# Bidirectional RWKV and retention token mixing with gated output projections

A Trainium2 kernel in Tile, and a series of changes to it. Each change is traced through the code, then its result is given.

The kernel normalises and modulates the input into high and low parts `self.uh` and `self.ul`, then phase1a projects them and stores the operands of each of eight head pairs in DRAM scratch. In phase1b, `rwkv` inverts chunk matrices and runs the recurrent chains of each pair in both directions, while `fill` draws projection matmuls from `self.work` to occupy TensorE. `chain_lat` collects a pair's output in the single-slot tile `oT`, and `rwkv_norm` later normalises it per 64-channel head with sums taken by a matmul against `self.ones`. Phase2 runs retention and the output projections. Tile orders reads and writes by the tiles they touch, and `pin` adds edges that fix the order of the chain and filler matmuls.

## The inputs

The reference program's inputs, by name, type and shape:

~~~text
x: float32 [1, 1024, 1024]
c: float32 [1, 1024]
ctx: float32 [1, 256, 1024]
c_ctx: float32 [1024]
norm_w: float32 [1, 1024]
ada_w: float32 [1, 1024, 3072]
ada_b: float32 [1, 3072]
w_in: float32 [1, 1024, 12544]
a_conv: float32 [1, 3, 3072]
a_w_up: float32 [1, 2, 64, 1024]
a_w0: float32 [1, 2, 1024]
a_a_up: float32 [1, 2, 64, 1024]
a_a0: float32 [1, 2, 1024]
a_k_k: float32 [1, 1024]
a_k_a: float32 [1, 1024]
a_r_k: float32 [1, 16, 64]
a_ln_w: float32 [1, 1024]
a_ln_b: float32 [1, 1024]
a_w_out: float32 [1, 1024, 1024]
r_decay: float32 [1, 2, 4]
r_ln_w: float32 [1, 2048]
r_ln_b: float32 [1, 2048]
r_w_out: float32 [1, 2048, 1024]
w_out: float32 [1, 1024, 1024]
final_norm_w: float32 [1024]
~~~

## The kernel

This version passes the check below. Parts that the changes do not touch are left out, as marked.

~~~python
import math
from contextlib import ExitStack
import numpy as np
import concourse.bass as bass
from concourse import mybir
F32 = mybir.dt.float32
F32R = mybir.dt.float32r
AF = mybir.ActivationFunctionType
ALU = mybir.AluOpType
PSUM = bass.MemoryType.PSUM
DRAM = bass.MemoryType.DRAM
P = 128
D = 1024
KT = 8
CTX = 256
LAT = 1024
T = CTX + LAT
NPAIR = 8
C = 64
NU = T // C
NCU = CTX // C
RH = 4
NORM_EPS = 1e-6
A_GN_EPS = 64e-5
R_GN_EPS = 1e-5
L2_EPS = 1e-12
CDEC = math.exp(-0.5)
EARLY = 6
LAG = 2
RES = 2
TAIL = 0
HEAD_FILL = 28.0
URGENT = 3000
PV_C, PV_CC, PV_NW, PV_AB, PV_CV, PV_W0, PV_A0 = 0, 8, 16, 24, 48, 120, 136
PV_KK, PV_KA, PV_RK, PV_LW, PV_LB, PV_RLW, PV_RLB = 152, 160, 168, 176, 184, 192, 208
NPV = 224
BLOCKS = ((0, 256), (256, 512), (768, 512))
LBLOCKS = BLOCKS[1:]
def constants():
    f = np.float32
    ident = np.eye(P, dtype=f)
    ones_bd = np.kron(np.eye(2), np.ones((64, 64))).astype(f)
    s = np.arange(64)
    strict = (s[:, None] < s[None, :]).astype(f)
    incl = (s[:, None] <= s[None, :]).astype(f)
    mask = np.concatenate([np.concatenate([0.5 * incl, incl], 0), np.concatenate([incl, 0.5 * incl], 0),
                           np.concatenate([strict, strict], 0),
                           np.repeat([0.5, 1.0], 64)[:, None], np.repeat([1.0, 0.5], 64)[:, None]], 1).astype(f)
    eye32 = np.broadcast_to(np.eye(32, dtype=f).reshape(1, 1024), (P, 1024))
    freqs = 10000.0 ** (-np.arange(64, dtype=np.float64) / 64)
    fr = np.concatenate([freqs, freqs])
    sg = np.concatenate([np.ones(64), -np.ones(64)])
    rope = np.concatenate([
        np.cos(fr[:, None] * np.arange(16)), np.sin(fr[:, None] * np.arange(16)) * sg[:, None],
# ... lines 55 to 58 left out
    dist = np.concatenate([np.maximum(i - j, 0), np.maximum(j - i, 0), i >= j, j >= i], 1)
    iot = np.broadcast_to(np.concatenate([np.arange(P) + 1, P - np.arange(P)]), (P, 2 * P))
    kdec = np.stack([P - 1 - np.arange(P), np.arange(P)], 1)
    return {
        "k_ident": ident, "k_ones": ones_bd, "k_mask": mask,
        "k_eye32": eye32,
# ... lines 65 to 72 left out
    def tiles(w):
        k, n = w.shape
        return w.reshape(k // P, P, n // P, P).transpose(2, 1, 0, 3)
# ... lines 76 to 91 left out
class Kern:
    def __init__(self, nc, tc, ins, out):
        self.nc, self.tc, self.ins, self.out = nc, tc, ins, out
        self.n = 0
        self.dbg = {}
        self.early = EARLY
    def nm(self, s):
        self.n += 1
        return f"{s}_{self.n}"
    def run(self, upto=9):
        nc, tc, ins = self.nc, self.tc, self.ins
        with ExitStack() as ctx:
            cp = ctx.enter_context(tc.tile_pool(name="const", bufs=1))
            dp = ctx.enter_context(tc.tile_pool(name="scratch", bufs=1, space=DRAM))
            self.cp, self.dp = cp, dp
            def const(name, shape, src):
                t = cp.tile(shape, F32, name=name)
                nc.sync.dma_start(t, src)
                return t
            self.pv = const("pv", [P, NPV], ins["pv"])
            self.ident = const("ident", [P, P], ins["k_ident"])
            self.ones = const("ones", [P, P], ins["k_ones"])
            self.mask = const("mask", [P, 3 * C + 2], ins["k_mask"])
            self.ph = cp.tile([P, NPV], F32, name="ph")
            nc.gpsimd.tensor_scalar(self.ph, self.pv, 0.5, None, op0=ALU.mult)
            self.pc = cp.tile([P, NPAIR, 2, NU], F32, name="pc")
            self.eps = cp.tile([P, 4], F32, name="eps")
            for i, e in enumerate((NORM_EPS, A_GN_EPS, R_GN_EPS, L2_EPS)):
                nc.gpsimd.memset(self.eps[:, i:i + 1], e)
            dr = lambda name, shape: dp.tile(shape, F32, name=name)
            self.kcD = dr("kcD", [NPAIR, 2, P, CTX])
            self.krD = dr("krD", [NPAIR, 2, P, 2, 16 * C])
            self.bkD = dr("bkD", [NPAIR, 2, P, NU, 2 * C])
            self.vtD = dr("vtD", [NPAIR, 2, 2, C, NU, C])
            self.scD = dr("scD", [NPAIR, P, 2, C])
            self.gD = dr("gD", [NPAIR, P, LAT])
            self.bonD = dr("bonD", [NPAIR, P, LAT])
            self.oD = dr("oD", [NPAIR, P, LAT])
            self.qD = dr("qD", [RH, P, 2, LAT])
            self.kD = dr("kD", [RH, P, 2, T])
            self.vD = dr("vD", [RH, T, 512])
            self.grD = dr("grD", [16, P, LAT])
            self.maD = dr("maD", [8, P, LAT])
            self.mbD = dr("mbD", [8, P, LAT])
            self.orD = dr("orD", [16, P, LAT])
            with ExitStack() as c1:
                up = c1.enter_context(tc.tile_pool(name="u", bufs=1))
                self.uh = [up.tile([P, T], F32R, name=f"uh{k}") for k in range(KT)]
                self.ul = [up.tile([P, T], F32R, name=f"ul{k}") for k in range(KT)]
                with tc.tile_pool(name="w1a", bufs=2) as wp:
                    self.phase0()
                    if upto >= 1:
                        self.phase1a(wp)
                if upto >= 2:
                    self.phase1b()
            if upto >= 4:
                self.phase2()
            if hasattr(self, "dump"):
                self.dump()
    def split(self, hi, lo, src, eng=None):
        nc = self.nc
        nc.scalar.copy(hi, src)
        (eng or nc.vector).tensor_tensor(lo, src, hi.bitcast(F32), op=ALU.subtract)
    def phase0(self):
        nc, tc, ins, pv = self.nc, self.tc, self.ins, self.pv
        with tc.tile_pool(name="p0", bufs=1) as p0, tc.tile_pool(name="p0x", bufs=3) as px, \
                tc.tile_pool(name="p0ps", bufs=2, space=PSUM) as pt, \
                tc.tile_pool(name="p0pa", bufs=1, space=PSUM) as pa:
            xnt = p0.tile([P, KT, T], F32, name="xnt")
            ss = p0.tile([P, 10], F32, name="ss")
            sil = p0.tile([P, KT, 2], F32, name="sil")
            sgm = p0.tile([P, 16], F32, name="sgm")
# ... lines 164 to 169 left out
            for t in range(10):
                xt = px.tile([P, D], F32, tag="x", name=f"x{t}", bufs=10)
                nc.sync.dma_start(xt, ins["x"][t * P:(t + 1) * P, :])
                xs.append(xt)
            pr = pa.tile([P, 512], F32, name="ada_ps")
            for k in range(KT):
                aw = px.tile([P, 2 * D], F32, tag="aw", name=f"aw{k}", bufs=2)
# ... lines 177 to 184 left out
            for t in range(10):
                nc.vector.tensor_scalar(xs[t], xs[t], ss[:, t:t + 1], None, op0=ALU.mult)
                for hh in range(2):
                    tp = pt.tile([P, 4, P], F32, tag="tp", name=f"tp{t}{hh}")
# ... lines 189 to 191 left out
            adr = px.tile([2, 4, 512], F32, tag="aw", name="adr", bufs=2)
            for q in range(4):
                nc.scalar.copy(adr[:, q, :], pr[32 * q:32 * q + 2, :])
            mp = pa.tile([P, 16, 2], F32, name="mod_ps")
# ... lines 196 to 198 left out
            mod = p0.tile([P, 16, 2], F32, name="mod")
            ab = pv[:, PV_AB:PV_AB + 16].rearrange("p (k o) -> p k o", o=1).broadcast_to([P, 16, 2])
            nc.vector.tensor_tensor(mod, mp, ab, op=ALU.add)
            amul = p0.tile([P, 8, 2], F32, name="amul")
# ... lines 203 to 213 left out
    def load_w(self, ct, pool):
        nc = self.nc
        raw = pool.tile([P, KT, P], F32, tag="wraw", name=f"wr{ct}", bufs=1)
        nc.sync.dma_start(raw, self.ins["w_in"][ct])
        hi = pool.tile([P, KT, P], F32R, tag="whi", name=f"wh{ct}", bufs=2)
        lo = pool.tile([P, KT, P], F32R, tag="wlo", name=f"wl{ct}", bufs=2)
        self.split(hi, lo, raw)
        return hi, lo
    def gemm(self, ct, blocks, pool, ps, evac):
        nc = self.nc
        hi, lo = self.load_w(ct, pool)
        for (t0, n) in blocks:
            acc = ps.tile([P, 512], F32, tag="gm", name=self.nm("gm"))
            for k in range(KT):
                nc.tensor.matmul(acc[:, :n], hi[:, k, :], self.uh[k][:, t0:t0 + n], start=(k == 0), stop=False)
                nc.tensor.matmul(acc[:, :n], hi[:, k, :], self.ul[k][:, t0:t0 + n], start=False, stop=False)
                nc.tensor.matmul(acc[:, :n], lo[:, k, :], self.uh[k][:, t0:t0 + n], start=False, stop=(k == KT - 1))
            evac(t0, n, acc[:, :n])
    def phase1a(self, wp):
        nc, tc, ins, pv = self.nc, self.tc, self.ins, self.pv
        with ExitStack() as c:
            l1 = c.enter_context(tc.tile_pool(name="lora", bufs=1, reuse_waits="tile"))
            self.sa = c.enter_context(tc.tile_pool(name="sta", bufs=1, reuse_waits="tile"))
            gps = c.enter_context(tc.tile_pool(name="gps1", bufs=4, space=PSUM, reuse_waits="tile"))
            self.aps = c.enter_context(tc.tile_pool(name="aps", bufs=3, space=PSUM, reuse_waits="tile"))
            self.tps = c.enter_context(tc.tile_pool(name="tps", bufs=1, space=PSUM, reuse_waits="tile"))
            self.scanm = l1.tile([P, NU // 2 * (C + 1)], F32, name="scanm")
            nc.gpsimd.memset(self.scanm, 1.0)
            nc.gpsimd.memset(self.scanm.rearrange("p (u j) -> p u j", j=C + 1)[:, :, 0:1], 0.0)
            self.rope = l1.tile([P, 320], F32, name="rope")
            nc.sync.dma_start(self.rope, ins["k_rope"])
            self.l1 = l1
            self.lx = [[l1.tile([P, T], F32R, name=f"lx{w}{d}") for d in range(2)] for w in range(2)]
# ... lines 247 to 268 left out
            def spread():
                calls[0] += 1
                while fill and total - len(fill) < (total - RES) * calls[0] // (6 * NPAIR):
                    fill.pop()()
# ... lines 273 to 279 left out
    def slot(self, name, dt=F32):
        t = self.sa.tile([P, NU * (C + 1)], dt, tag="s", name=self.nm(name), bufs=10)
        return t
    def conv_proj(self, ct, wi, lat_only, wp, gps, name):
        nc, pv = self.nc, self.pv
        xp = self.slot("xp")
# ... lines 286 to 300 left out
    def stage_a(self, p, wp, gps, bonus):
        nc, pv = self.nc, self.pv
        col = lambda base: pv[:, base + p:base + p + 1]
        ur = self.l1.tile([P, 2, 2, P], F32, tag="ur", name=self.nm("ur"))
        nc.sync.dma_start(ur, self.ins["lup"][p])
        uh = self.l1.tile([P, 2, 2, P], F32R, tag="uph", name=self.nm("uph"), bufs=2)
        ul = self.l1.tile([64, 2, 2, P], F32R, tag="upl", name=self.nm("upl"), bufs=2)
# ... lines 308 to 316 left out
        for (t0, n) in BLOCKS:
            a = self.aps.tile([P, 512], F32, tag="a", name=self.nm("ssk"))
# ... lines 319 to 325 left out
        for d in range(2):
# ... lines 327 to 332 left out
            for q in range(0, 10, 4):
                m = min(4, 10 - q)
                tp = self.tps.tile([P, 512], F32, tag="t", name=self.nm("vtp"))
# ... lines 336 to 352 left out
        def bonus():
            bon = self.slot("bon")
            for b in range(2):
                a = self.aps.tile([P, 512], F32, tag="a", name=self.nm("bon"))
                nc.tensor.matmul(a, self.ones, kds[:, CTX + 512 * b:CTX + 512 * b + 512], start=True, stop=True)
                nc.vector.scalar_tensor_tensor(bon[:, 512 * b:512 * b + 512], a, 0.5, vc[:, CTX + 512 * b:CTX + 512 * b + 512],
                                               op0=ALU.mult, op1=ALU.mult)
            nc.gpsimd.dma_start(self.bonD[p], bon[:, :LAT])
        return bonus
    def lora(self, z, w, d, t0, n):
        (uh, ul), x = self.up, self.lx[w][d]
        self.nc.tensor.matmul(z, uh[:, w, d, :], x[:, t0:t0 + n], start=True, stop=False)
        self.nc.tensor.matmul(z, ul[:, w, d, :], x[0:64, t0:t0 + n], start=False, stop=True)
    def stage_a_dir(self, p, d, kc, kk, rc, kds):
# ... lines 367 to 377 left out
        for (t0, n) in BLOCKS:
            z = self.aps.tile([P, 512], F32, tag="a", name=self.nm("z"))
# ... lines 380 to 387 left out
            za = self.aps.tile([P, 512], F32, tag="a", name=self.nm("za"))
# ... lines 389 to 403 left out
        bk = self.sa.tile([P, NU, 2 * C], F32, tag="bk", name=self.nm("bk"), bufs=1)
        segs = ((0, NU),) if d == 0 else ((0, NCU), (NCU, NU))
        def rv(t, u0, u1):
            v = c64(t)[:, u0:u1, :]
            return v if d == 0 else v[:, ::-1, ::-1]
        for (u0, u1) in segs:
            for src, s0, s1 in ((av, 0, C), (kd, C, 0)):
                x, y = rv(src, u0, u1), c64(pi)[:, u0:u1, :]
                nc.vector.tensor_tensor(bk[0:64, u0:u1, s0:s0 + C], x[0:64], y[0:64], op=ALU.mult)
                nc.gpsimd.tensor_tensor(bk[64:128, u0:u1, s1:s1 + C], x[64:128], y[64:128], op=ALU.mult)
        nc.gpsimd.dma_start(self.bkD[p, d], bk)
        kr = self.sa.tile([P, 2, 16 * C], F32, tag="bk", name=self.nm("kr"), bufs=1)
# ... lines 416 to 419 left out
        nc.vector.tensor_tensor(kr4[:, 0], pe3[:, NCU:, 0:C], rv(kk, NCU, NU), op=ALU.mult)
        r3 = rc[:, :LAT].rearrange("p (u j) -> p u j", j=C)
        if d == 1:
            r3 = r3[:, ::-1, ::-1]
# ... lines 424 to 426 left out
        if kds is not None:
            nc.vector.tensor_tensor(kd[:, CTX:T], kd[:, CTX:T], kds[:, CTX:T], op=ALU.add)
        return kd
    def mm(self, *a, **k):
        return self.pin(self.nc.tensor.matmul(*a, **k))
    def pin(self, ins):
        if self.last_pe is not None:
            self.tc.add_manual_dep(ins.ins, self.last_pe, mybir.DependencyInfo(
                mybir.DependencyClass.NoSync, mybir.DependencyReason.DATA), reason="order of the tensor engine")
        self.last_pe = ins.ins.name
        return ins
    def phase1b(self):
        nc, tc = self.nc, self.tc
        with ExitStack() as c:
            self.rw = c.enter_context(tc.tile_pool(name="rw", bufs=1, side="right", reuse_waits="tile"))
            self.pA = c.enter_context(tc.tile_pool(name="pA", bufs=3, space=PSUM, reuse_waits="tile"))
            self.pC = c.enter_context(tc.tile_pool(name="pC", bufs=2, space=PSUM, reuse_waits="tile"))
            self.pO = c.enter_context(tc.tile_pool(name="pO", bufs=1, space=PSUM, reuse_waits="tile"))
            self.gps = c.enter_context(tc.tile_pool(name="gps2", bufs=2, space=PSUM, reuse_waits="tile"))
            self.st = c.enter_context(tc.tile_pool(name="st1b", bufs=2, reuse_waits="tile"))
            self.wp = c.enter_context(tc.tile_pool(name="w1b", bufs=1, reuse_waits="tile"))
            gates = [(66 + i, self.grD[i], True) for i in range(16)]
            gates += [x for i in range(8) for x in ((82 + i, self.maD[i], False), (90 + i, self.mbD[i], False))]
            gates = gates[:len(gates) - self.early]
            jobs = []
            for h in range(RH):
                for vv in range(2):
                    jobs.append((2, [(50 + 4 * h + 2 * vv, self.vD[h][:, 256 * vv:256 * vv + 256])]))
                    jobs.append((1, [gates.pop(0)]))
            while gates:
                jobs.append((2, gates[:2]))
                jobs.append((1, gates[2:3]))
                gates = gates[3:]
            jobs = [j for j in jobs if j[1]]
            self.left = sum(10 * KT * 3 * 0.107 if len(j) == 2 else 2 * KT * 3 * 0.2135 for _, js in jobs for j in js)
            self.debt = 0.0
            self.work = self.filler(jobs)
            self.last_pe = None
            self.rwkv()
            for _ in self.work:
                pass
    def fill(self, us):
        self.debt += min(us, self.left)
        while self.debt > 0:
            t = next(self.work, None)
            if t is None:
                break
            self.debt -= t
            self.left -= t
    def load_job(self, job):
        size, cols = job
        hi = self.wp.tile([P, size, KT, P], F32R, tag=f"hi{size}", name=self.nm("wh"))
        lo = self.wp.tile([P, size, KT, P], F32R, tag=f"lo{size}", name=self.nm("wl"))
        v = len(cols[0]) == 2
        for i in range(size if v else len(cols)):
            src = self.ins["w_in"][cols[0][0] + i if v else cols[i][0]]
            for k in range(0, KT, 4):
                raw = self.rw.tile([P, 4, P], F32, tag="hn", name=self.nm("wraw"), bufs=3)
# ... lines 485 to 488 left out
    def filler(self, jobs):
        nxt = self.load_job(jobs[0])
        for n, (size, cols) in enumerate(jobs):
            hi, lo = nxt
            nxt = self.load_job(jobs[n + 1]) if n + 1 < len(jobs) else None
            if len(cols[0]) == 2:
                yield from self.v_proj(cols[0][1], hi, lo)
            else:
                for i, (ct, dst, silu) in enumerate(cols):
                    yield from self.gate_late(dst, silu, hi[:, i], lo[:, i])
    def gate_late(self, dst, silu, hi, lo):
        nc = self.nc
        for (t0, n) in LBLOCKS:
            acc = self.gps.tile([P, 512], F32, tag="gm", name=self.nm("gm"))
            for k in range(KT):
                self.mm(acc, hi[:, k, :], self.uh[k][:, t0:t0 + n], start=(k == 0), stop=False)
                yield 0.2135
                self.mm(acc, hi[:, k, :], self.ul[k][:, t0:t0 + n], start=False, stop=False)
                yield 0.2135
                self.mm(acc, lo[:, k, :], self.uh[k][:, t0:t0 + n], start=False, stop=(k == KT - 1))
                yield 0.2135
            self.gate_out(acc, dst[:, t0 - CTX:t0 - CTX + n], silu, self.st)
    def gate_out(self, acc, dst, silu, sp):
        nc = self.nc
        st = sp.tile([P, 512], F32, tag="st", name=self.nm("gp"), bufs=2 + (sp is self.sa))
        nc.scalar.activation(st, acc, AF.Tanh, scale=0.5)
        if silu:
            nc.vector.scalar_tensor_tensor(st, st, 1.0, acc, op0=ALU.add, op1=ALU.mult)
        nc.sync.dma_start(dst, st)
    def gate_proj(self, ct, dst, silu, wp, gps, sp):
        self.gemm(ct, LBLOCKS, wp, gps,
                  lambda t0, n, a: self.gate_out(a, dst[:, t0 - CTX:t0 - CTX + n], silu, sp))
    def v_proj(self, dst, hi, lo):
        nc = self.nc
        for t in range(0, 10, 2):
            acc = self.gps.tile([P, 2, 256], F32, tag="gm", name=self.nm("gv"))
# ... lines 525 to 535 left out
            st = self.st.tile([P, 2, 256], F32, tag="st", name=self.nm("vst"), bufs=2)
            nc.scalar.copy(st, acc)
            nc.sync.dma_start(dst[t * P:(t + 2) * P, :].rearrange("(i q) c -> q i c", q=P), st)
    def rope_proj(self, ct, dst, part, ro, with_ctx, wp, gps, sp):
# ... lines 540 to 548 left out
        def evac(t0, n, a):
            st = sp.tile([P, 512], F32, tag="st", name=self.nm("rp"), bufs=3)[:, :n]
# ... lines 551 to 557 left out
            tm = sp.tile([P, 512], F32, tag="tm", name=self.nm("tm"), bufs=1)
# ... lines 559 to 563 left out
            nc.sync.dma_start(o, st)
        self.gemm(ct, BLOCKS if with_ctx else LBLOCKS, wp, gps, evac)
    def ada_gate(self, cb, pg):
        nc, ins = self.nc, self.ins
        row = cb.tile([1, D], F32, name="grow", bufs=1)
        nc.sync.dma_start(row, ins["ada_row"])
        sgm = cb.tile([P, KT], F32, name="gsgm", bufs=1)
        sil = cb.tile([P, KT], F32, name="gsil", bufs=1)
        nc.scalar.activation(sgm, self.pv[:, 0:8], AF.Tanh, scale=0.5)
        nc.vector.scalar_tensor_tensor(sil, sgm, 1.0, self.ph[:, 0:8], op0=ALU.add, op1=ALU.mult)
        acc = pg.tile([P, 512], F32, tag="ps", name="gacc", bufs=6)
        for k in range(KT):
            aw = cb.tile([P, D], F32, tag="agw", name=self.nm("agw"), bufs=2)
# ... lines 577 to 580 left out
        for q in range(2):
            nc.vector.tensor_tensor(row[:, 512 * q:512 * q + 512], acc[32 * q:32 * q + 1, :],
                                    row[:, 512 * q:512 * q + 512], op=ALU.add)
        one = cb.tile([1, P], F32, name="one", bufs=1)
        nc.gpsimd.memset(one, 1.0)
        for q in range(2):
            b = pg.tile([P, 512], F32, tag="ps", name=f"gb{q}", bufs=6)
            nc.tensor.matmul(b, one, row[:, 512 * q:512 * q + 512], start=True, stop=True)
            nc.scalar.mul(self.gate[:, 512 * q:512 * q + 512], b, 0.5)
    HEADS = ((0, slice(0, 64), slice(64, 128)), (1, slice(64, 128), slice(0, 64)))
    def rwkv(self):
        pds = [[(p, d) for p in range(4 * g, 4 * g + 4) for d in range(2)] for g in range(2)]
        jobs = [[(p, d, 0) for p, d in pd] for pd in pds]
        jobs += [[(p, d, u) for u in range(NCU, NU, 4) for d in range(2)] for p in range(NPAIR)]
        jobs.append(None)
        start = lambda n: self.inverses(n, jobs[n]) if jobs[n] else iter(())
        self.t2 = {}
        self.inv = start(0)
        n = 0
        while next(self.inv, 0) is None:
            n += 1
            self.fill(5.0 if 9 <= n <= 16 else 1.5)
        self.steps = 32 + 16 * NPAIR
        for g in range(2):
            self.inv = start(g + 1)
            for q in range(2):
                self.chain_ctx(pds[g][4 * q:4 * q + 4], self.t2[g][q])
            self.drain()
        mats = [self.chunk_mats(self.chunk_loads(0, d, NCU)) for d in range(2)]
        for p in range(NPAIR):
            self.inv = start(p + 3)
            mats = self.chain_lat(p, self.t2.pop(p + 2), mats)
            self.drain()
    def drain(self):
        for _ in self.inv:
            pass
    def load_k(self, dst, p, d, u0, rows=slice(0, P)):
        if u0 < NCU:
            self.nc.sync.dma_start(dst, self.kcD[p, d, rows].rearrange("p (u j) -> p u j", j=C))
        else:
            src = self.krD[p, d, rows, 0].rearrange("p (u j) -> p u j", j=C)
            self.nc.sync.dma_start(dst, src[:, u0 - NCU:u0 - NCU + 4, :])
    def load_bk(self, p, d, u0):
        bk = self.rw.tile([P, 4, 2 * C], F32, tag="bk", name=self.nm("bk"), bufs=4)
        self.nc.sync.dma_start(bk, self.bkD[p, d][:, u0:u0 + 4, :])
        return bk
    def inverses(self, n, subs):
        nc, rw = self.nc, self.rw
        inv = lambda name: rw.tile([P, 32, 32], F32, tag="inv", name=self.nm(name), bufs=3)
        self.t2[n] = t2 = [rw.tile([P, 16, C], F32, tag="t2", name=self.nm("T2"), bufs=4) for _ in range(2)]
        def load(sub):
            kt = rw.tile([P, 4, C], F32, tag="kt", name=self.nm("kt"), bufs=2)
            self.load_k(kt, *sub)
            return self.load_bk(*sub), kt
        dt = inv("D")
        nxt = load(subs[0])
        yield
        for q in range(8):
            bk, kt = nxt
            if q < 7:
                nxt = load(subs[q + 1])
            pa = self.pA.tile([P, 4, C], F32, tag="A", name=self.nm("B"))
            for i in range(4):
                for h, ch, va in self.HEADS:
                    nc.tensor.matmul(pa[ch, i, :], bk[ch, i, C * h:C * h + C], kt[ch, i, :], start=True, stop=True)
            for b in (0, 64):
                for r in (0, 32):
# ... lines 648 to 657 left out
        for j in range(31):
            n, m = 31 - j, j + 1
            tmp = rw.tile([P, 256], F32, tag="tmp", name=self.nm("tmp"), bufs=1)
# ... lines 661 to 673 left out
        for q in range(2):
# ... lines 675 to 678 left out
            pi = self.pA.tile([P, 16, 32], F32, tag="A", name=self.nm("I"))
# ... lines 680 to 685 left out
            pi = self.pA.tile([P, 16, 32], F32, tag="A", name=self.nm("I"))
# ... lines 687 to 695 left out
    def chunk_loads(self, p, d, u0):
        nc, rw = self.nc, self.rw
        bk = self.load_bk(p, d, u0)
        ka = rw.tile([P, 3, 4, C], F32, tag="ka", name=self.nm("ka"), bufs=4)
        for h, ch, va in self.HEADS:
            self.load_k(ka[ch, 2 * h], p, d, u0, ch)
        if u0 >= NCU:
            src = self.krD[p, d, :, 1].rearrange("p (u j) -> p u j", j=C)
            nc.sync.dma_start(ka[:, 1], src[:, u0 - NCU:u0 - NCU + 4, :])
        return bk, ka, u0 < NCU
    def chunk_mats(self, loads):
# ... lines 707 to 710 left out
        if ctx:
            pk = self.pA.tile([P, 4, C], F32, tag="A", name=self.nm("A"))
# ... lines 713 to 717 left out
        else:
            aa = rw.tile([P, 2, 4, C], F32, tag="aa", name=self.nm("aa"), bufs=4)
            for h, ch, va in self.HEADS:
                pa = self.pA.tile([P, 4, 2, C], F32, tag="A", name=self.nm("A"))
# ... lines 722 to 726 left out
        pt = self.pA.tile([P, 4, 2 * C], F32, tag="A", name=self.nm("bt"))
        for i in range(4):
            self.pin(nc.tensor.transpose(pt[:, i, :], bk[:, i, :], self.ident))
        bt = rw.tile([P, 4, 2 * C], F32, tag="bt", name=self.nm("bt"), bufs=4)
# ... lines 731 to 733 left out
    def chain_step(self, chains, sv, uv, extra):
# ... lines 735 to 739 left out
        px = self.pC.tile([P, n, C], F32, tag="C", name=self.nm("X"))
# ... lines 741 to 743 left out
        xs = rw.tile([P, n, C], F32, tag="xs", name=self.nm("xs"), bufs=1)
# ... lines 745 to 748 left out
        pu = self.pC.tile([P, n, C], F32, tag="C", name=self.nm("U"))
# ... lines 750 to 758 left out
    def chain_state(self, chains, pcs, sv, uv, new):
        nc, rw = self.nc, self.rw
        n = len(chains)
        sp = rw.tile([P, n, C], F32, tag="sp", name=self.nm("sp"), bufs=1)
        for h, ch, va in self.HEADS:
            nc.gpsimd.tensor_tensor(sp[ch], sv[ch, h], pcs[ch].broadcast_to([64, n, C]), op=ALU.mult)
        ps = self.pC.tile([P, n, C], F32, tag="C", name=self.nm("S"))
# ... lines 766 to 773 left out
    def load_v(self, dsts, p, d, u0, n):
        for dst in dsts:
            for h, ch, va in self.HEADS:
                self.nc.sync.dma_start(dst(h)[va], self.vtD[p, d, h][:, u0:u0 + n, :])
    def step_inv(self, n=1):
        for _ in range(n):
            next(self.inv, None)
    def chain_ctx(self, pd, t2):
        nc, rw = self.nc, self.rw
        new = lambda tag: rw.tile([P, 2, 4, C], F32, tag=tag, name=self.nm(tag), bufs=2)
        p0 = pd[0][0]
        def values(s):
            vals[s] = new("sv"), new("uv")
            for t in vals[s]:
                for h, ch, va in self.HEADS:
                    src = self.vtD[p0:p0 + 2, :, h, :, s, :].rearrange("p d q c -> q p d c")
                    nc.sync.dma_start(t[va, h].rearrange("q (p d) c -> q p d c", d=2), src)
# ... lines 791 to 801 left out
        for s in range(4):
# ... lines 803 to 810 left out
            else:
                end = rw.tile([P, 4, C], F32, tag="xs", name=self.nm("send"), bufs=1)
# ... lines 813 to 818 left out
    def chain_lat(self, p, t2, mats):
        nc, rw = self.nc, self.rw
        oT = rw.tile([P, LAT], F32, tag="oT", name=self.nm("oT"), bufs=1)
        new = lambda tag: rw.tile([P, 2, 2, 4, C], F32, tag=tag, name=self.nm(tag), bufs=2)
        def values(b):
            r = new("sv"), new("uv")
            for d in range(2):
                self.load_v([lambda h, t=t: t[:, h, d] for t in r], p, d, NCU + 4 * b, 4)
            return r
        vals = {0: values(0)}
        for h, ch, va in self.HEADS:
            nc.sync.dma_start(vals[0][0][ch, h, :, 0, :], self.scD[p, ch])
        for b in range(4):
            u0 = NCU + 4 * b
            nxt, loads = [], {}
            def load(d):
                if b < 3:
                    loads[d] = self.chunk_loads(p, d, u0 + 4)
                elif p + 1 < NPAIR:
                    loads[d] = self.chunk_loads(p + 1, d, NCU)
            def mat(d):
                if d in loads:
                    nxt.append(self.chunk_mats(loads[d]))
            svt, uvt = vals[b]
            po = self.pO.tile([P, 2, 4, C], F32, tag="O", name=self.nm("O"))
            for i in range(4):
                s = 4 * b + i
                sv, uv = svt[:, :, :, i, :], uvt[:, :, :, i, :]
                chains = [(ka, bt, t2[b // 2][:, 4 * (2 * (b % 2) + d) + i, :], i)
                          for d, (ka, aa, bt) in enumerate(mats)]
                extra = (lambda: mat(i - 1) if i in (1, 2) else None,
                         lambda: self.step_inv(3 if s < 3 else 1))
                if i < 2:
                    load(i)
                if i == 2 and b < 3:
                    vals[b + 1] = values(b + 1)
                share = self.chain_step(chains, sv, uv, extra)
                if s < 15:
                    nx = svt[:, :, :, i + 1, :] if i < 3 else vals[b + 1][0][:, :, :, 0, :]
                    pcs = self.pc[:, p, :, u0 + i:u0 + i + 1]
                    self.chain_state(chains, pcs, sv, uv, lambda h, ci: nx[:, h, ci, :])
                for d, (ka, aa, bt) in enumerate(mats):
                    for h, ch, va in self.HEADS:
                        self.mm(po[ch, d, i, :], sv[ch, h, d, :], ka[ch, 1, i, :], start=True, stop=False)
                    for h, ch, va in self.HEADS:
                        self.mm(po[ch, d, i, :], uv[:, h, d, :], aa[:, h, i, :], start=False, stop=True)
                if i < 3:
                    self.fill(share)
            f = oT[:, 256 * b:256 * b + 256]
            r = oT[:, LAT - 256 * b - 256:LAT - 256 * b][:, ::-1]
            pf = po[:, 0].rearrange("p a c -> p (a c)")
            pr = po[:, 1].rearrange("p a c -> p (a c)")
            if b < 2:
                nc.scalar.copy(f, pf)
                nc.scalar.copy(r, pr)
            else:
                nc.vector.tensor_tensor(f, pf, f, op=ALU.add)
                nc.vector.tensor_tensor(r, pr, r, op=ALU.add)
            self.fill(share)
            mats = nxt
        nc.sync.dma_start(self.oD[p], oT)
        return mats
    def phase2(self):
        nc, tc = self.nc, self.tc
        with ExitStack() as c:
            pool = lambda name, **k: tc.tile_pool(name=name, bufs=1, reuse_waits="tile", **k)
            self.ap = c.enter_context(pool("acts"))
            self.wp = c.enter_context(pool("wout"))
            ps = c.enter_context(pool("psA", space=PSUM))
            with ExitStack() as c2:
                self.re = c2.enter_context(pool("re"))
                self.pR = c2.enter_context(pool("pR", space=PSUM))
                tc.keep_in_program_order(nc.scalar.preload_act_table_set("natural_log_exp_and_others"))
                self.retention()
                self.out_a(ps)
                early = [self.act(self.orD, k, 0, f"a{k}") for k in range(8)]
            ac = c.enter_context(pool("act3"))
            ps = c.enter_context(pool("psB", space=PSUM))
            self.phase3(early, ac, ps)
    def weights(self, src, kt):
        n = 1024 // kt
        tile = lambda tag, dt, bufs: self.wp.tile([P, kt, n], dt, tag=tag, name=self.nm(tag), bufs=bufs)
        raw, hi, lo = tile("raw", F32, 2), tile("hi", F32R, 3), tile("lo", F32R, 3)
        self.nc.sync.dma_start(raw, src)
        for k in range(0, kt, kt // 4):
            ks = slice(k, k + kt // 4)
            self.split(hi[:, ks], lo[:, ks], raw[:, ks])
        return hi, lo
    def act(self, src, k, t0, tag, pool=None):
        raw = self.ap.tile([P, 512], F32, tag="ar", name=self.nm("ar"), bufs=2)
        self.nc.sync.dma_start(raw, src[k][:, t0:t0 + 512])
        hl = (pool or self.ap).tile([P, 2, 512], F32R, tag=tag, name=self.nm("act"), bufs=1)
        self.split(hl[:, 0], hl[:, 1], raw)
        return hl
    def prod(self, acc, w, a, first, last):
        hi, lo = w
        n = len(a)
        for k, x in enumerate(a):
            self.nc.tensor.matmul(acc, hi[:, k, :], x[:, 0], start=first and k == 0, stop=False)
            self.nc.tensor.matmul(acc, hi[:, k, :], x[:, 1], start=False, stop=False)
            self.nc.tensor.matmul(acc, lo[:, k, :], x[:, 0], start=False, stop=last and k == n - 1)
    def out_a(self, ps):
        nc = self.nc
        for t0 in (0, 512):
            oa = [self.rwkv_norm(k, t0, ps) for k in range(8)]
            for m in range(8):
                pa = ps.tile([P, 512], F32, tag="ps", name=self.nm("ya"), bufs=2)
                self.prod(pa, self.weights(self.ins["wa"][m], 8), oa, True, True)
                ma = self.wp.tile([P, 512], F32, tag="ma", name=self.nm("ma"), bufs=2)
                nc.sync.dma_start(ma, self.maD[m][:, t0:t0 + 512])
                nc.vector.scalar_tensor_tensor(ma, ma, 1.0, pa, op0=ALU.add, op1=ALU.mult)
                nc.sync.dma_start(self.maD[m][:, t0:t0 + 512], ma)
    def rwkv_norm(self, p, t0, ps):
        nc = self.nc
        col = lambda base: self.ph[:, base + p:base + p + 1]
        psum = lambda name: ps.tile([P, 512], F32, tag="ps", name=self.nm(name), bufs=2)
        x = self.ap.tile([P, 512], F32, tag="ar", name=self.nm("ar"), bufs=2)
        nc.sync.dma_start(x, self.oD[p][:, t0:t0 + 512])
        pm = psum("mu")
        nc.tensor.matmul(pm, self.ones, x, start=True, stop=True)
        nc.vector.scalar_tensor_tensor(x, pm, -1.0 / 64, x, op0=ALU.mult, op1=ALU.add)
        sq = self.wp.tile([P, 512], F32, tag="sq", name=self.nm("sq"), bufs=1)
        nc.scalar.activation(sq, x, AF.Square)
        pq = psum("va")
        nc.tensor.matmul(pq, self.ones, sq, start=True, stop=True)
        nc.scalar.activation(sq, pq, AF.Ln, bias=self.eps[:, 1:2], scale=1.0 / 64)
        nc.scalar.activation(sq, sq, AF.Exp, scale=-0.5)
        nc.vector.tensor_tensor(x, x, sq, op=ALU.mult)
        nc.vector.tensor_scalar(x, x, col(PV_LW), col(PV_LB), op0=ALU.mult, op1=ALU.add)
        for src, op in ((self.bonD, ALU.add), (self.gD, ALU.mult)):
            t = self.wp.tile([P, 512], F32, tag="ma", name=self.nm("bg"), bufs=2)
            nc.sync.dma_start(t, src[p][:, t0:t0 + 512])
            nc.gpsimd.tensor_tensor(x, x, t, op=op)
        hl = self.ap.tile([P, 2, 512], F32R, tag=f"a{p}", name=self.nm("act"), bufs=1)
        self.split(hl[:, 0], hl[:, 1], x)
        return hl
    def retention(self):
        nc, re, ins = self.nc, self.re, self.ins
        one = lambda name, shape: re.tile(shape, F32, name=name)
        rd = one("rd", [1, 8])
        nc.sync.dma_start(rd, ins["rdec"])
        lg = one("lg", [P, 8])
        lg1 = one("lg1", [P, 8])
        nc.gpsimd.partition_broadcast(lg1, rd, channels=P)
        nc.scalar.activation(lg, lg1, AF.Exp)
        nc.vector.tensor_scalar(lg, lg, -1.0, None, op0=ALU.mult)
        cd = one("cd", [P, 8])
        nc.scalar.activation(cd, lg, AF.Exp, scale=float(P))
        kdt = one("kdt", [P, 2])
        nc.sync.dma_start(kdt, ins["k_kdec"])
        dist = one("dist", [P, 4, P])
        nc.sync.dma_start(dist.rearrange("p a b -> p (a b)"), ins["k_dist"])
        io = one("io", [P, 2, P])
        nc.sync.dma_start(io.rearrange("p a b -> p (a b)"), ins["k_iota"])
        self.tails = []
        for h in range(RH):
            self.ret_head(h, lg, cd, kdt, dist, io)
        for t in self.tails:
            next(t)
    def ret_head(self, h, lg, cd, kdt, dist, io):
        nc, re, ins, pv = self.nc, self.re, self.ins, self.pv
        tl = lambda tag, shape, bufs: re.tile(shape, F32, tag=tag, name=self.nm(tag), bufs=bufs)
# ... lines 981 to 983 left out
        for d in range(2):
            lgd = lg[:, 4 * d + h:4 * d + h + 1]
            nc.scalar.activation(kd[:, d:d + 1], kdt[:, d:d + 1], AF.Exp, scale=lgd)
            nc.scalar.activation(qd[:, d, :], io[:, d, :], AF.Exp, scale=lgd)
            nc.scalar.activation(md[:, d, :], dist[:, d, :], AF.Exp, scale=lgd)
# ... lines 989 to 996 left out
        def keys(c):
            kt = tl("rs", [P, 2, 256], 8)
            nc.sync.dma_start(kt, self.kD[h][:, :, 256 * c:256 * c + 256])
            tp = self.pR.tile([P, 2, 256], F32, tag="R", bufs=6, name=self.nm("ktp"))
# ... lines 1001 to 1009 left out
        def state(x, c, old, d, tag, bufs):
            new = tl(tag, [P, 2, 512], bufs)
            for k in range(2):
                a = self.pR.tile([P, 512], F32, tag="R", bufs=6, name=self.nm("st"))
                nc.tensor.matmul(a, x[d][:, c % 2, P * k:P * k + P], vt[c], start=True, stop=True)
                if old is None:
                    nc.scalar.copy(new[:, k, :], a)
                else:
                    nc.vector.scalar_tensor_tensor(new[:, k, :], old[:, k, :], cd[:, 4 * d + h:4 * d + h + 1], a,
                                                   op0=ALU.mult, op1=ALU.add)
            return new
# ... lines 1021 to 1029 left out
        for c in range(2, 10):
# ... lines 1031 to 1046 left out
            ps = self.pR.tile([P, P], F32, tag="R", bufs=6, name=self.nm("sc"))
# ... lines 1048 to 1051 left out
            po = self.pR.tile([P, 512], F32, tag="R", bufs=6, name=self.nm("ro"))
# ... lines 1053 to 1064 left out
    def ret_norm(self, h, t0, po, tl):
# ... lines 1066 to 1077 left out
        pt = self.pR.tile([P, 4, P], F32, tag="R", bufs=6, name=self.nm("ot"))
# ... lines 1079 to 1088 left out
    def phase3(self, early, ac, ps):
        nc, ins = self.nc, self.ins
        tile = lambda shape, tag, bufs=1, dt=F32: ac.tile(shape, dt, tag=tag, name=self.nm(tag), bufs=bufs)
        psum = lambda n, name: ps.tile([P, n], F32, tag="ps", name=self.nm(name), bufs=6)
# ... lines 1093 to 1145 left out
def kernel(**inputs):
    import concourse.bacc as bacc
    import concourse.tile as tile
    from concourse.bass_utils import run_bass_kernel_spmd
    arrays = {f"in_{k}": v for k, v in layout(inputs).items()}
    nc = bacc.Bacc("TRN2", target_bir_lowering=False, num_devices=1)
    ins = {k[3:]: nc.dram_tensor(k, v.shape, F32, kind="ExternalInput").ap() for k, v in arrays.items()}
    out = nc.dram_tensor("out_0", (LAT, D), F32, kind="ExternalOutput").ap()
    with tile.TileContext(nc, schedule_with_timeline_sim=True) as tc:
        Kern(nc, tc, ins, out).run()
    r = run_bass_kernel_spmd(nc, [arrays], core_ids=[0])
    return np.asarray(r.results[0]["out_0"]).reshape(1, LAT, D)
~~~

## The check

Each version is built for the chip and then run in the instruction-level simulator with its race detector on. The run must end, and the outputs must be finite and agree with the reference within bounds. A version can fail by a data race (a PSUM bank conflict among them), a semaphore race, a deadlock, NaN or inf, wrong values, a read of memory that it has not written, or a refusal by the build. The simulator fills memory that was never written with NaN and refuses most reads of bytes that still belong to an earlier tile. Tile gives a tile its slot at its first write; tiles of one tag take their slots in the order in which the code first writes them, while other ready work may be reordered; a deadlock over slots is found when the kernel is built.

## Change 1, to the kernel above

~~~diff
--- before.py
+++ after.py
@@ -437,6 +437,7 @@
         return ins
     def phase1b(self):
         nc, tc = self.nc, self.tc
+        nc.gpsimd.tensor_scalar(self.ones, self.ones, 1.0 / 64, None, op0=ALU.mult)
         with ExitStack() as c:
             self.rw = c.enter_context(tc.tile_pool(name="rw", bufs=1, side="right", reuse_waits="tile"))
             self.pA = c.enter_context(tc.tile_pool(name="pA", bufs=3, space=PSUM, reuse_waits="tile"))
~~~

The change adds one GpSimd instruction at the start of phase1b that multiplies self.ones in place by 1/64. Two things are to be checked: whether every matmul that reads self.ones in phase1a, the one in bonus included, is ordered before the in-place write, and whether each result that rwkv_norm takes from self.ones after it carries the factor 1/64 exactly once.

`ones_bd` holds 1 in its two 64 by 64 diagonal blocks, and `const("ones", ...)` loads it. `run` calls `self.phase1a(wp)` before `self.phase1b()`. `bonus` takes its PSUM tile from `self.aps`, a pool that ends with phase1a, so its matmul is traced before the GpSimd instruction. Tile records the write after that read and makes the write wait. The first place holds.

`rwkv_norm` runs in phase2, where every nonzero entry of `self.ones` is now 1/64. `nc.tensor.matmul(pm, self.ones, x, start=True, stop=True)` therefore leaves the mean m of 64 channels in `pm`. The next line still multiplies `pm` by `-1.0 / 64`, so `x` becomes x - m/64, and 63/64 of the mean stays.

With S the sum of squares of that `x`, `pq` holds S/64, and the Ln activation applies `scale=1.0 / 64` again: S/4096. Apart from the epsilon, Exp at -0.5 then gives a reciprocal deviation eight times that of S/64. The factor enters twice in both results, and the values passed to `prod` are wrong.

Verdict: it gives wrong values.

Result: the version gave wrong values.

~~~text
output 0 (1, 1024, 1024): relative error 7.002e-01 (under 2e-2 is asked for); farthest at (0, 594, 897): 36.233802795410156 for -39.65402603149414
~~~

## Change 2, to the kernel above

~~~diff
--- before.py
+++ after.py
@@ -126,7 +126,7 @@
             self.scD = dr("scD", [NPAIR, P, 2, C])
             self.gD = dr("gD", [NPAIR, P, LAT])
             self.bonD = dr("bonD", [NPAIR, P, LAT])
-            self.oD = dr("oD", [NPAIR, P, LAT])
+            self.ogD = dr("ogD", [NPAIR, P, LAT])
             self.qD = dr("qD", [RH, P, 2, LAT])
             self.kD = dr("kD", [RH, P, 2, T])
             self.vD = dr("vD", [RH, T, 512])
@@ -594,7 +594,7 @@
         jobs += [[(p, d, u) for u in range(NCU, NU, 4) for d in range(2)] for p in range(NPAIR)]
         jobs.append(None)
         start = lambda n: self.inverses(n, jobs[n]) if jobs[n] else iter(())
-        self.t2 = {}
+        self.t2, self.norm = {}, iter(())
         self.inv = start(0)
         n = 0
         while next(self.inv, 0) is None:
@@ -611,6 +611,8 @@
             self.inv = start(p + 3)
             mats = self.chain_lat(p, self.t2.pop(p + 2), mats)
             self.drain()
+        for _ in self.norm:
+            self.fill(2.0)
     def drain(self):
         for _ in self.inv:
             pass
@@ -846,8 +848,8 @@
                 sv, uv = svt[:, :, :, i, :], uvt[:, :, :, i, :]
                 chains = [(ka, bt, t2[b // 2][:, 4 * (2 * (b % 2) + d) + i, :], i)
                           for d, (ka, aa, bt) in enumerate(mats)]
-                extra = (lambda: mat(i - 1) if i in (1, 2) else None,
-                         lambda: self.step_inv(3 if s < 3 else 1))
+                extra = (lambda: mat(i - 1) if i in (1, 2) else next(self.norm, None) if i == 0 else None,
+                         lambda: (self.step_inv(3 if s < 3 else 1), next(self.norm, None) if i == 1 else None))
                 if i < 2:
                     load(i)
                 if i == 2 and b < 3:
@@ -876,8 +878,35 @@
                 nc.vector.tensor_tensor(r, pr, r, op=ALU.add)
             self.fill(share)
             mats = nxt
-        nc.sync.dma_start(self.oD[p], oT)
+        self.norm = self.rwkv_norm(p, oT)
         return mats
+    def rwkv_norm(self, p, oT):
+        nc, rw = self.nc, self.rw
+        col = lambda base: self.ph[:, base + p:base + p + 1]
+        half = lambda tag: rw.tile([P, 512], F32, tag="hn", name=self.nm(tag), bufs=3)
+        xs = [oT[:, 512 * b:512 * b + 512] for b in range(2)]
+        for x in xs:
+            pm = self.pA.tile([P, 512], F32, tag="A", name=self.nm("mu"))
+            nc.tensor.matmul(pm, self.ones, x, start=True, stop=True)
+            nc.vector.scalar_tensor_tensor(x, pm, -1.0 / 64, x, op0=ALU.mult, op1=ALU.add)
+        yield
+        sqs = [half("sq") for _ in range(2)]
+        for x, sq in zip(xs, sqs):
+            nc.scalar.activation(sq, x, AF.Square)
+            pq = self.pA.tile([P, 512], F32, tag="A", name=self.nm("va"))
+            nc.tensor.matmul(pq, self.ones, sq, start=True, stop=True)
+            nc.scalar.activation(sq, pq, AF.Ln, bias=self.eps[:, 1:2], scale=1.0 / 64)
+        for x, sq in zip(xs, sqs):
+            nc.scalar.activation(sq, sq, AF.Exp, scale=-0.5)
+            nc.vector.tensor_tensor(x, x, sq, op=ALU.mult)
+            nc.vector.tensor_scalar(x, x, col(PV_LW), col(PV_LB), op0=ALU.mult, op1=ALU.add)
+        for b, x in enumerate(xs):
+            for src, op in ((self.bonD, ALU.add), (self.gD, ALU.mult)):
+                t = half("bg")
+                nc.sync.dma_start(t, src[p][:, 512 * b:512 * b + 512])
+                nc.gpsimd.tensor_tensor(x, x, t, op=op)
+            nc.sync.dma_start(self.ogD[p][:, 512 * b:512 * b + 512], x)
+        yield
     def phase2(self):
         nc, tc = self.nc, self.tc
         with ExitStack() as c:
@@ -920,7 +949,7 @@
     def out_a(self, ps):
         nc = self.nc
         for t0 in (0, 512):
-            oa = [self.rwkv_norm(k, t0, ps) for k in range(8)]
+            oa = [self.act(self.ogD, k, t0, f"a{k}") for k in range(8)]
             for m in range(8):
                 pa = ps.tile([P, 512], F32, tag="ps", name=self.nm("ya"), bufs=2)
                 self.prod(pa, self.weights(self.ins["wa"][m], 8), oa, True, True)
@@ -928,30 +957,6 @@
                 nc.sync.dma_start(ma, self.maD[m][:, t0:t0 + 512])
                 nc.vector.scalar_tensor_tensor(ma, ma, 1.0, pa, op0=ALU.add, op1=ALU.mult)
                 nc.sync.dma_start(self.maD[m][:, t0:t0 + 512], ma)
-    def rwkv_norm(self, p, t0, ps):
-        nc = self.nc
-        col = lambda base: self.ph[:, base + p:base + p + 1]
-        psum = lambda name: ps.tile([P, 512], F32, tag="ps", name=self.nm(name), bufs=2)
-        x = self.ap.tile([P, 512], F32, tag="ar", name=self.nm("ar"), bufs=2)
-        nc.sync.dma_start(x, self.oD[p][:, t0:t0 + 512])
-        pm = psum("mu")
-        nc.tensor.matmul(pm, self.ones, x, start=True, stop=True)
-        nc.vector.scalar_tensor_tensor(x, pm, -1.0 / 64, x, op0=ALU.mult, op1=ALU.add)
-        sq = self.wp.tile([P, 512], F32, tag="sq", name=self.nm("sq"), bufs=1)
-        nc.scalar.activation(sq, x, AF.Square)
-        pq = psum("va")
-        nc.tensor.matmul(pq, self.ones, sq, start=True, stop=True)
-        nc.scalar.activation(sq, pq, AF.Ln, bias=self.eps[:, 1:2], scale=1.0 / 64)
-        nc.scalar.activation(sq, sq, AF.Exp, scale=-0.5)
-        nc.vector.tensor_tensor(x, x, sq, op=ALU.mult)
-        nc.vector.tensor_scalar(x, x, col(PV_LW), col(PV_LB), op0=ALU.mult, op1=ALU.add)
-        for src, op in ((self.bonD, ALU.add), (self.gD, ALU.mult)):
-            t = self.wp.tile([P, 512], F32, tag="ma", name=self.nm("bg"), bufs=2)
-            nc.sync.dma_start(t, src[p][:, t0:t0 + 512])
-            nc.gpsimd.tensor_tensor(x, x, t, op=op)
-        hl = self.ap.tile([P, 2, 512], F32R, tag=f"a{p}", name=self.nm("act"), bufs=1)
-        self.split(hl[:, 0], hl[:, 1], x)
-        return hl
     def retention(self):
         nc, re, ins = self.nc, self.re, self.ins
         one = lambda name, shape: re.tile(shape, F32, name=name)
~~~

The change moves rwkv_norm from out_a into a generator that chain_lat and rwkv advance, and stores its result in ogD, which replaces oD. Two things are to be checked: whether a pair's rwkv_norm is through with the single oT slot before the next pair's first write to oT, and whether the "hn" slots shared with load_job are always freed without a circular wait.

`oT` has one slot, and a pair's new tile takes it at its first write, `nc.scalar.copy(f, pf)`, after step i == 3 of block 0. In that block the first callable of `extra` advances the previous pair's generator at i == 0, which issues the means. The second advances it at i == 1, which issues everything down to the stores into `ogD`. Every access to the old `oT` is thus traced before the new write, which waits for them. The loop closing `rwkv` issues pair 7.

"hn" has three slots, and no `fill` runs inside a generator segment. Two slots hold `sqs`; the four "bg" tiles each have one GpSimd reader, traced right after the load, so one slot suffices for them. `raw` is local to `load_job`, and `filler` keeps only `hi, lo = nxt`. Job sizes alternate 2 and 1, so loading job n + 1 replaces weights of job n - 1, whose matmuls are already traced. Every wait for an "hn" slot thus points to earlier instructions, and no circle can form over these slots.

Verdict: it passes the check.

Result: the version passed the check.

## Change 3, on top of change 2

~~~diff
--- before.py
+++ after.py
@@ -888,16 +888,16 @@
         for x in xs:
             pm = self.pA.tile([P, 512], F32, tag="A", name=self.nm("mu"))
             nc.tensor.matmul(pm, self.ones, x, start=True, stop=True)
-            nc.vector.scalar_tensor_tensor(x, pm, -1.0 / 64, x, op0=ALU.mult, op1=ALU.add)
+            nc.vector.tensor_tensor(x, x, pm, op=ALU.subtract)
         yield
         sqs = [half("sq") for _ in range(2)]
         for x, sq in zip(xs, sqs):
             nc.scalar.activation(sq, x, AF.Square)
             pq = self.pA.tile([P, 512], F32, tag="A", name=self.nm("va"))
             nc.tensor.matmul(pq, self.ones, sq, start=True, stop=True)
-            nc.scalar.activation(sq, pq, AF.Ln, bias=self.eps[:, 1:2], scale=1.0 / 64)
+            nc.scalar.copy(sq, pq)
+            nc.gpsimd.tensor_tensor(sq, sq, self.eps[:, 3:4].broadcast_to([P, 512]), op=ALU.pow)
         for x, sq in zip(xs, sqs):
-            nc.scalar.activation(sq, sq, AF.Exp, scale=-0.5)
             nc.vector.tensor_tensor(x, x, sq, op=ALU.mult)
             nc.vector.tensor_scalar(x, x, col(PV_LW), col(PV_LB), op0=ALU.mult, op1=ALU.add)
         for b, x in enumerate(xs):
~~~

The change makes rwkv_norm subtract pm directly and replaces its Ln and Exp activations by a copy and a GpSimd power with self.eps[:, 3:4]. Two things are to be checked: whether the matmuls with self.ones leave the mean in pm and the variance in pq, and whether self.eps[:, 3:4] holds the exponent that turns sq into the reciprocal standard deviation.

`self.ones` is loaded from `ones_bd`, whose diagonal blocks hold 1, not 1/64, and the version it starts from never rescales it. A matmul computes `lhsT.T @ rhs`, as the Trainium skill states under "TensorE: Matmul & The Clock Gate", so the one into `pm` contracts over partitions and `pm` holds the sum of 64 channels, 64m for a mean m. `nc.vector.tensor_tensor(x, x, pm, op=ALU.subtract)` leaves x - 64m in place of x - m. `pq` likewise holds a sum of 64 squares, taken of these wrongly centred values, and no 1/64 follows.

`run` fills `self.eps` by `enumerate((NORM_EPS, A_GN_EPS, R_GN_EPS, L2_EPS))`, so column 3 is `L2_EPS`, 1e-12. The power needs the exponent -0.5. For a positive normal fp32 value the logarithm stays below 90 in magnitude, so the power differs from 1 by less than 1e-10 and rounds to 1.0. `nc.vector.tensor_tensor(x, x, sq, op=ALU.mult)` then scales nothing.

The subtraction is the earlier fault, since it executes in the first segment. Together the faults send uncentred, unnormalised values to `ogD`.

Verdict: it gives wrong values.

Result: the version gave wrong values.

~~~text
output 0 (1, 1024, 1024): relative error 1.350e+00 (under 2e-2 is asked for); farthest at (0, 490, 473): 67.95492553710938 for -68.38601684570312
~~~
